# A change to a kernel

A Trainium2 kernel in raw Bass. Each change is traced through the code before it is run; then its result is given, and at the end why.

## The inputs

From the reference program:

~~~python
D_MODEL = 1024
BATCH = 1
SEQ = 512
DEPTH = 1
CHUNK = 64
MAX_STREAM_CHUNKS = 64
POOL_WINDOWS = (2, 4, 8, 16)
POOL_GROUPS = len(POOL_WINDOWS)
D_POOL = D_MODEL // 2
POOL_GW = D_POOL // POOL_GROUPS
D_CONV = D_MODEL // 2
CONV_WIDTH = 31
N_HEADS = 8
QK_NOPE = 64
QK_ROPE = 32
V_HEAD = 64
Q_LORA = 384
KV_LORA = 256
ROPE_THETA = 10000.0
Q_BLOCK = 128
N_BRANCH = 3
OFF_CONV = D_POOL
OFF_Q = OFF_CONV + 2 * D_CONV
OFF_KV = OFF_Q + Q_LORA
OFF_KR = OFF_KV + KV_LORA
OFF_GATE = OFF_KR + QK_ROPE
D_IN = OFF_GATE + N_BRANCH * D_MODEL
IN_SPLITS = (OFF_CONV, OFF_Q, OFF_KV, OFF_KR, OFF_GATE)
N_EXPERTS = 16
N_GROUPS = 4
EXPERTS_PER_GROUP = N_EXPERTS // N_GROUPS
TOPK_GROUPS = 1
TOP_K = 2
D_EXPERT = 512
MOE_BLOCK = 128
D_PLE = 256
DEEPNORM_ALPHA = (2 * DEPTH) ** 0.25
DEEPNORM_BETA = (8 * DEPTH) ** -0.25
LN_EPS = 1e-5
RMS_EPS = 1e-6
DEPTH_2 = 2
N_EVEN = (DEPTH_2 + 1) // 2
N_ODD = DEPTH_2 // 2
ALPHA = (2 * DEPTH_2) ** 0.25
BETA = (8 * DEPTH_2) ** -0.25
def setup_inputs(seed=0):
    out = dict(first_inputs(seed))
    for name, value in second_inputs(seed + 1).items():
        if name != "x":
            out[name + "_2"] = value
    return out
def setup_inputs(seed=0):
    import zlib
    import numpy as np
    out = dict(_drawn_inputs(seed))
    spreads = {}
    factors = {'conv_ln_b': 3.173,
     'q_norm_g': 5.097,
     'kv_norm_g': 4.255,
     'ssm_conv_b_2': 8.0,
     'ssm_d_2': 3.714,
     'ssm_norm_g_2': 8.0,
     'ffn_conv_b_2': 8.0}
    for name, (base, spread) in spreads.items():
        noise = np.random.default_rng([zlib.crc32(name.encode()), seed]).standard_normal(out[name].shape)
        drawn = base * np.exp(spread * noise) if base else spread * noise
        out[name] = jnp.asarray(drawn.astype(out[name].dtype))
    for name, factor in factors.items():
        out[name] = (out[name] * factor).astype(out[name].dtype)
    return out
~~~

## The kernel

This version passes the check below. Parts that the changes do not touch are left out, as marked.

~~~python
from contextlib import ExitStack
import numpy as np
import concourse.bass as bass
from concourse import mybir
F32 = mybir.dt.float32
I32 = mybir.dt.int32
ALU = mybir.AluOpType
ACT = mybir.ActivationFunctionType
AX = mybir.AxisListType
P = 128
S = 512
D = 1024
C8 = D // P
NT = S // P
NS = 4
SLAB = 8
# ... lines 17 to 22 left out
NB = (NEEDED + 1) // 2 * 2 + 2
# ... lines 24 to 43 left out
def starts(rows, k):
    out, at = {}, 0
# ... lines 46 to 51 left out
A0, _ = starts(AUX, 1)
# ... lines 53 to 67 left out
ES = 12
# ... lines 69 to 92 left out
def build(nc, w_stream, x, p, positions, par, cst, sel16, x_tok, y_slots, out):
    with ExitStack() as ctx:
        def sb(name, cols, dt=F32):
            return ctx.enter_context(nc.sbuf_tensor(name, [P, cols], dt))
        def sem(name):
            return ctx.enter_context(nc.semaphore(name))
        ring = sb("ring", NS * SLAB * P)
        Xt, Rt, SQt = sb("X", C8 * S), sb("R", C8 * S), sb("SQ", C8 * S)
        X, R, SQ = (t[:, :].rearrange("p (c s) -> p c s", s=S) for t in (Xt, Rt, SQt))
# ... lines 102 to 106 left out
        bank = [ctx.enter_context(nc.psum_tensor(f"bank{i}", [P, S], F32)) for i in range(8)]
# ... lines 108 to 112 left out
        e_mout, e_aout = [sem(f"e_mout{i}") for i in range(4)], [sem(f"e_aout{i}") for i in range(4)]
        m_full, a_full = sem("m_full"), sem("a_full")
# ... lines 115 to 127 left out
        merged = sem("merged")
# ... lines 129 to 134 left out
        xg_loaded, yo_sent = [sem(f"xg_loaded{n}") for n in range(2)], [sem(f"yo_sent{n}") for n in range(2)]
# ... lines 136 to 154 left out
        def ar(at, n, w=S, rows=slice(0, P)):
# ... lines 156 to 161 left out
        PW = ar(_m["PW"], 2, 528)
        CQ, CKV, KT = ar(_m["CQ"], 3), ar(_m["CKV"], 2), ar(_m["KT"], 2)
        KR, COS, SIN = (arena[:, _m[n]:_m[n] + S] for n in ("KR", "COS", "SIN"))
        RT, MSG, MG = ar(_m["RT"], 2), ar(_m["SG"], 2), ar(_m["MG"], 8)
        H0 = TAPS - 1
        XG, XST, YO = ar(_o["XG"], 2, D), ar(_o["XST"], 2 * C8, P), ar(_o["YO"], 2, D)
        SGB, ACTB, ACTT = (arena[:, _o[n]:_o[n] + S] for n in ("SGB", "ACTB", "ACTT"))
        PG, XTK, YG, MT = ar(_o["PG"], 8), ar(_o["XTK"], 4, D), ar(_o["YG"], 2 * NT, D), ar(_o["MT"], 4, D)
# ... lines 170 to 190 left out
        LAST = 3
        def gate_tile(b):
            return 4 * b - 2 if b else 0
        def down_tile(b, last=False):
            return 4 * b + (2 if last else 4)
# ... lines 196 to 201 left out
        def down_slab(b, last=False):
            return 12 * b + (8 if last else 16)
        ERING = arena[:, _o["MT"]:_o["MT"] + ES * SLAB * P]
# ... lines 205 to 212 left out
        DT, DTE, ACS, TK = (arena[:, _s[n]:_s[n] + S] for n in ("DTV", "DTE", "ACS", "TK"))
# ... lines 214 to 256 left out
        def pair_block(slab, q, k):
            at = ((slab + q // 2) % NS) * SLAB * P + (4 * (q % 2) + k) * P
# ... lines 259 to 279 left out
        def norm(name, c, src, dst, g, b, eps, fn=ACT.Identity, sq=SQ):
            NORMS[name] = dict(c=c, src=src, dst=dst, g=g, b=b, eps=eps, fn=fn, ln=b is not None, sq=sq, **total)
            total["centred"] += c if b is not None else 0
# ... lines 283 to 285 left out
        norm("qrms", 3, CQ, CQ, "q_norm_g", None, "rms_eps", sq=R)
        norm("kvrms", 2, CKV, CKV, "kv_norm_g", None, "rms_eps", sq=R[:, 4:8])
        norm("convln", 4, ZB[:, 8:12], ZB[:, 8:12], "conv_ln_g", "conv_ln_b", "ln_eps", ACT.Silu,
             sq=ar(_m["KH"] + 2048, 4))
        norm("grms0", 4, YY[:, 8:12], YY[:, 8:12], "ssm_norm_g", None, "ln_eps", sq=ZS)
        norm("grms1", 4, YY[:, 12:16], YY[:, 12:16], "ssm_norm_g", None, "ln_eps")
        RNORM = {name: dict(index=n, first=T0[stage] + {"sout": 4, "down0": -4, "down1": -4}.get(stage, 0), alpha=alpha)
                 for n, (name, stage, alpha) in enumerate((
                     ("ln1", "wout", ALPHA1), ("lnm0", "sout", ALPHA2), ("lnf0", "down0", ALPHA2),
# ... lines 295 to 300 left out
        def r_tile(name, m, h):
            return RNORM[name]["first"] + (m if m < 4 else m + 4 * h)
# ... lines 303 to 308 left out
        def norm_done(name, k=None):
            return NORMS[name]["scaled"] + (NORMS[name]["c"] if k is None else k + 1)
        def pg_tile(m, h=0):
            return T0["pg"] + m if m < 6 else T0["ple"] + 6 * h + m - 2
# ... lines 313 to 320 left out
        LN = {"ln_in": dict(index=0, src=X), "ln2": dict(index=1, src=R)}
# ... lines 322 to 328 left out
        def m_read(eng, t, i=None, per=0):
            eng.wait_ge(m_out[t % 4], lin(i, per // 4, t // 4 + 1))
        def a_read(eng, t, i=None, per=0):
            eng.wait_ge(a_out[t % 4], lin(i, per // 4, t // 4 + 1))
# ... lines 333 to 335 left out
            eng.wait_ge(e_afull, lin(i, 8, t + 1))
        def em_read(eng, t, i=None):
            eng.wait_ge(e_mout[t % 4], lin(i, 2, t // 4 + 1))
        def ea_read(eng, t, i=None):
# ... lines 340 to 345 stand in the diff
        def _(sp):
            for h in range(2):
                sp.dma_start(X[:, :, HALF[h]], x[:, HALF[h]].rearrange("(c p) s -> p c s", p=P))\
                    .then_inc(x_loaded[h], 16)
# ... lines 350 to 353 left out
            def load(slab, row, i=None, per=0):
                if slab >= NS:
                    sp.wait_ge(slab_used, lin(i, per, slab - NS + 1))
                src = w_stream[row] if isinstance(row, int) else w_stream[bass.ds(row, 1)].rearrange("o p n -> p (o n)")
                sp.dma_start(ring[:, (slab % NS) * SLAB * P:(slab % NS + 1) * SLAB * P], src)\
                    .then_inc(slab_full[slab % NS], 16)
            def run(first, last, back):
                rounds = (last - first) // NS
                with sp.Fori(0, rounds) as i:
                    for slab in range(first, first + NS):
                        load(slab, i * NS + (slab - back), i, NS)
                for slab in range(first + rounds * NS, last):
# ... lines 366 to 371 left out
            def expert(b, i=None, k=0):
                col = BEI[0:1, b:b + 1] if i is None else BEI[0:1, bass.ds(i * 2 + k, 1)]
                return sp.value_load(col, min_val=0, max_val=EXPERTS - 1)
            def loads(e, slab0, n, row0, i=None):
                for j in range(n):
# ... lines 377 to 380 left out
                    sp.dma_start(ERING[:, (slab % ES) * SLAB * P:(slab % ES + 1) * SLAB * P],
                                 w_stream[bass.ds(row, 1)].rearrange("o p n -> p (o n)"))\
                        .then_inc(e_full[slab % ES], 16)
            rounds = rounds_to_run(sp)
# ... lines 385 to 391 left out
            with sp.Fori(0, rounds) as i:
# ... lines 393 to 395 left out
            loads(expert(LAST, rounds, LAST), down_slab(LAST, True), 4, 8, rounds)
# ... lines 397 to 403 left out
        def _(pe):
            st = dict(n=0, b=0, pending=False)
            def weights(width=1, i=None, per=0):
# ... lines 407 to 410 left out
                at = ((st["n"] % NS) * SLAB + st["b"]) * P
                st["b"] += width
                if st["b"] == SLAB:
                    st["b"], st["n"] = 0, st["n"] + 1
                return ring[:, at:at + width * P]
            def signal(ins, final=None):
                if final is not None:
                    ins.then_inc(final, 1)
# ... lines 419 to 425 stand in the diff
                    w = weights(1, i, per_s)
                    if norm:
# ... lines 428 to 437 stand in the diff
                    body(i)
                assert st["n"] == n0 + slabs and st["b"] == 0
                st["n"] = n0 + slabs * rounds
            def stats(name, waits=(), between=None):
# ... lines 442 to 445 left out
                if n["ln"]:
# ... lines 447 to 453 left out
                    if between:
                        between()
# ... lines 456 to 462 left out
            def provisional_mean(name):
# ... lines 464 to 467 left out
                else:
                    m_read(pe, r_tile(name, 0, 0))
                pe.matmul(abank(t)[:, :], mean_p, R[:, 0], start=True, stop=True).then_inc(a_full, 1)
            def half_mean(name, h):
                t = A0[f"{name}_{h}"]
                if t >= 4:
                    a_read(pe, t - 4)
                pe.wait_ge(half_summed, 2 * LN[name]["index"] + h + 1)
                for n in range(2):
                    mm = pe.matmul(abank(t)[:, 0:H], mean_d, half_sums(h)[:, n], start=(n == 0),
                                   stop=(n == 1 and name == "ln_in"))
                if name == "ln2":
                    a_read(pe, t - 1)
                    for n in range(2):
                        mm = pe.matmul(abank(t)[:, 0:H], mean_d, R[:, 6 + n, HALF[h]], start=False, stop=(n == 1))
                mm.then_inc(a_full, 1)
            def half_mean_square(name, h):
                t = A0[f"{name}_{h}"] + 1
                if t >= 4:
                    a_read(pe, t - 4)
                pe.wait_ge(half_squared, 8 * LN[name]["index"] + 4 * h + 4)
                for n in range(2):
                    pe.matmul(abank(t)[:, 0:H], mean_d, SQ[:, 6 + n, HALF[h]], start=(n == 0), stop=False)
                pe.wait_ge(half_squares, 2 * LN[name]["index"] + h + 1)
                for n in range(2):
                    mm = pe.matmul(abank(t)[:, 0:H], mean_d, SQ[:, n, HALF[h]], start=False, stop=(n == 1))
                mm.then_inc(a_full, 1)
            def r_stats(name, h):
                t = A0[name] + 1 + 2 * h
                a_read(pe, t - 4)
                pe.wait_ge(r_sums, 2 * RNORM[name]["index"] + h + 1)
                pe.matmul(abank(t)[:, 0:H], mean_d, SUM[:, HALF[h]], start=True, stop=False)
                m_read(pe, r_tile(name, 7, h))
                pe.matmul(abank(t)[:, 0:H], mean_d, R[:, 7, HALF[h]], start=False, stop=True).then_inc(a_full, 1)
                a_read(pe, t - 3)
                pe.matmul(abank(t + 1)[:, 0:H], mean_d, SUMSQ[:, HALF[h]], start=True, stop=False)
                pe.wait_ge(r_squared, r_square(name, 7, h))
                pe.matmul(abank(t + 1)[:, 0:H], mean_d, square_of(7)[:, HALF[h]], start=False, stop=True)\
                    .then_inc(a_full, 1)
            def last_tiles(name, rhs, free=None):
                for h in range(2):
# ... lines 509 to 524 stand in the diff
            def four_by_halves(t0, name, between):
                n0 = st["n"]
                for h in range(2):
                    for j in range(4):
                        t, slab = t0 + j, n0 + j
                        if h == 0:
                            if t >= 4:
                                m_read(pe, t - 4)
                            pe.wait_ge(slab_full[slab % NS], 16 * (slab // NS + 1))
                        for k in range(C8):
                            if j == 0:
                                pe.wait_ge(*done(name, h, k))
                            at = ((slab % NS) * SLAB + k) * P
                            mm = pe.matmul(mbank(t)[:, HALF[h]], ring[:, at:at + P], X[:, k, HALF[h]],
# ... lines 539 to 543 left out
                        if (h, j) in between:
                            between[h, j]()
                st["n"] += 4
            def attention(name, first, second, third=None, fourth=None):
                a = ATT[name]
                K = a["K"]
                def scores(h, i=None):
                    pe.wait_ge(att_q, lin(i, 2, a["h0"] + h + 1))
                    for n in range(NT):
                        q, t = NT - 1 - n, T0[name] + 4 * h + n
                        m_read(pe, t - 4, i, 8)
                        k = a["KH"][0:K, h, 0:(q + 1) * P] if i is None else \
                            one(a["KH"][0:K, bass.ds(i * 2 + h, 1), 0:(q + 1) * P])
# ... lines 557 to 568 left out
                def values(h, i=None):
# ... lines 570 to 573 left out
                    for n, blocks in enumerate((((0, 0, 0), (1, 1, 512)),
                                                ((0, 2, 256), (1, 2, 640), (2, 2, 896), (3, 3, 1152)))):
                        t = values_tile(name, h, n)
                        for k, q, at in blocks:
                            cols = (2 * n + 2 - q) * P
                            for e in range(2):
                                mm = pe.matmul(abank(t)[64 * e:64 * e + 64, H - cols:H], a["VB"][:, 4 * e + k, :],
                                               a["PTS"][e][:, at:at + cols], start=(k == 0), stop=(k == 2 * n + 1))
# ... lines 582 to 606 left out
            def products_of(stage, norm, between=None):
# ... lines 608 to 626 left out
                def eight_products():
                    for h in range(2):
                        for n in range(4):
# ... lines 630 to 635 left out
                            for k in range(C8):
                                if n == 0:
                                    pe.wait_ge(*done(norm, h, k))
# ... lines 639 to 647 left out
                def begin(p, i, first=False):
# ... lines 649 to 658 left out
                def product(p, out, w, v, start, used=0, normed=False, between=None):
                    for n, k in enumerate(chunk_pairs(p)):
                        if normed:
                            pe.wait_ge(*done(norm, 0, 2 * k))
# ... lines 663 to 697 left out
            def seven_products(stage, norm, between):
                eight_products, begin, pair = products_of(stage, norm, between)
                eight_products()
                if stage in ("s_in", "fqk"):
                    if stage == "s_in":
                        sixteen_rows("dt", "w_dt")
                    else:
                        sixteen_rows("f", "w_f")
                    for p in range(2, PAIRS[stage]):
                        pair(p, None, p == 2)
                else:
                    pair(2, None, True)
                    pair(3, None)
                    with pe.Fori(2, FT // 2) as i:
                        pair(0, i)
                        pair(1, i)
                st["n"] += 2 * PAIRS[stage]
            Xr = [X[:, k] for k in range(C8)]
            pe.wait_ge(constants_loaded, 16)
            half_mean("ln_in", 0)
            half_mean_square("ln_in", 0)
            half_mean("ln_in", 1)
            four_by_halves(T0["in"], "ln_in", {(0, 1): lambda: half_mean_square("ln_in", 1)})
            tile(T0["in"] + 4, Xr)
# ... lines 722 to 729 left out
            for n in range(8):
                if n < 4:
                    st_tile_free(pe, "in", n)
                tile(T0["uq"] + n, [CQ[:, k] for k in range(3)], norm="qrms" if n == 0 else None)
            for n in range(4):
                tile(T0["uk"] + n, [CKV[:, k] for k in range(2)], norm="kvrms" if n == 0 else None)
# ... lines 736 to 752 left out
            eight_gates, begin_gates, pair_of_gates = products_of("gates", "ln_in")
# ... lines 754 to 765 left out
            for p in range(12):
                pair_of_gates(p, None, p == 0, p == 0)
                st["n"] += 2
                if p == 7:
                    stats("convln", [(merged, 1)], lambda: projections(7))
# ... lines 771 to 777 stand in the diff
                    a_read(pe, t - 4)
                for k in range(C8):
                    if q in (0, 2):
                        pe.wait_ge(*done("ln1", q // 2, k))
# ... lines 782 to 785 left out
            def x_by_token():
                for q in range(NT):
                    for half in range(2):
                        t = A0["xtok1"] + 2 * q + half
# ... lines 790 to 794 left out
            def stats_and_route():
                r_stats("ln1", 1)
# ... lines 797 to 802 left out
            def count():
                t = A0["count"]
# ... lines 805 to 814 left out
            def slot_table():
                t = A0["slots"]
                a_read(pe, t - 4)
                pe.wait_ge(slots_split, 9)
                for g in range(2 * NT):
                    mm = pe.matmul(abank(t)[:, 0:NB], LANE[:, g], INBLK[:, g], start=(g == 0), stop=(g == 2 * NT - 1))
# ... lines 821 to 828 stand in the diff
                for k, w_ in enumerate(lhs):
                    slab = slab0 + k // 2
# ... lines 831 to 837 stand in the diff
            def x_transposes(b, i=None):
                pe.wait_ge(xg_loaded[b % 2], lin(i, 16, 16 * (b // 2 + 1)))
                for n in range(3):
                    t = xt_tile(b) + n
                    if t >= 4:
                        ea_read(pe, t - 4, i)
                    for j in range(3 * n, min(3 * n + 3, C8)):
                        tr = pe.transpose(abank(t)[:, (j - 3 * n) * P:(j - 3 * n + 1) * P],
                                          XG[:, b % 2, j * P:(j + 1) * P], ident)
                    tr.then_inc(e_afull, 1)
            def act_transposes(b, i=None):
                t = actt_tile(b)
                em_read(pe, gate_tile(b) + 1, i)
                ea_read(pe, t - 4, i)
                for j in range(4):
                    tr = pe.transpose(abank(t)[:, j * P:(j + 1) * P], ACTB[:, j * P:(j + 1) * P], ident)
# ... lines 854 to 859 left out
            def down(b, i=None, last=False):
                ea_read(pe, actt_tile(b), i)
                for half in range(2):
                    wide(down_tile(b, last) + half, [ACTT[:, k * P:(k + 1) * P] for k in range(4)],
                         down_slab(b, last) + 2 * half, i)
            def block_of_slots(b, i=None):
                up(b, 0, i)
                act_transposes(b - 1, i)
# ... lines 868 to 881 stand in the diff
            block_of_slots(2)
            block_of_slots(3)
            rounds = rounds_to_run(pe)
            with pe.Fori(0, rounds) as i:
                block_of_slots(4, i)
# ... lines 887 to 896 stand in the diff
                p_chunks = [PLE[:, k] for k in range(2)]
                for j in range(6):
                    t = T0["ple"] + 4 + 6 * h + j
                    slab, block = (n0 + j, 0) if j < 2 else (n0 + 2, 2 * (j - 2))
                    m_read(pe, t - 4)
                    if h == 0 and block == 0:
                        pe.wait_ge(slab_full[slab % NS], 16 * (slab // NS + 1))
                    chunks = Xr if j < 2 else p_chunks
                    for k, v in enumerate(chunks):
                        at = ((slab % NS) * SLAB + block + k) * P
                        mm = pe.matmul(mbank(t)[:, 0:H], ring[:, at:at + P], v[:, HALF[h]],
# ... lines 908 to 917 stand in the diff
                for j in range(4):
                    t = A0[f"mout{h}"] + j
                    a_read(pe, t - 4)
                    for n in range(4):
# ... lines 922 to 926 left out
            ple_half(1, lambda: half_mean("ln2", 0))
            st["n"] += 3
            token_transposes(1)
            def sixteen_rows(name, w):
                t = A0[name]
                a_read(pe, t - 4)
                for k in range(C8):
# ... lines 934 to 941 stand in the diff
                    n, k = at // C8, at % C8
                    t = T0["sout"] + n
                    if k == 0 and n < 4:
                        st_tile_free(pe, "s_in", n)
                    elif k == 0:
                        m_read(pe, t - 4)
                    mm = pe.matmul(mbank(t)[:, :], weights(1), YY[:, k], start=(k == 0), stop=(n < 4 and k == C8 - 1))
                    signal(mm, m_full if n < 4 and k == C8 - 1 else None)
                first_done[0] += count
# ... lines 951 to 1096 left out
        def _(act):
# ... lines 1098 to 1171 left out
            def attention(name, early):
# ... lines 1173 to 1183 left out
                def transposed(h, n, i=None):
                    t, at, w = transposed_tile(name, h, n), (0, 512, 896)[n], (512, 384, 384)[n]
                    a_ready(act, t, i, 8)
                    act.activation(a["PTS"][h % 2][:, at:at + w], abank(t)[:, 0:w], ACT.Copy).then_inc(a_out[t % 4], 1)
                def output(h, n, i=None):
# ... lines 1189 to 1191 left out
                    act.activation(o, abank(t)[:, 0:H], ACT.Copy).then_inc(a_out[t % 4], 1)
# ... lines 1193 to 1230 left out
            def copies(stage, p, i=None):
                a, e, b, c = (st_bank(stage, n)[:, 0:H] for n in range(4))
                act.wait_ge(st_prod, st_at("prod", stage, p, 1, i))
                act.activation(b, a, ACT.Copy).then_inc(st_copy, 1)
                act.wait_ge(st_prod, st_at("prod", stage, p, 2, i))
                act.activation(PROD[stage], e, ACT.Copy).then_inc(st_copy, 1)
# ... lines 1237 to 1239 left out
                act.activation(c, b, ACT.Copy).then_inc(st_copy, 1)
# ... lines 1241 to 1261 left out
            act.activation(UP[:, 3, 16:16 + S], mbank(t)[:, :], ACT.Copy).then_inc(m_out[t % 4], 1)
# ... lines 1263 to 1286 left out
            def split_heads(dst, t, j, scale):
                m_ready(act, t)
                act.activation(dst[0:64, 2 * j], mbank(t)[0:64, :], ACT.Copy, scale=scale).then_inc(act_step, 1)
                act.activation(dst[0:64, 2 * j + 1], mbank(t)[64:128, :], ACT.Copy, scale=scale)\
# ... lines 1291 to 1295 left out
            def latent_values():
                for k in range(4):
                    t = A0["uv"] + k
                    a_ready(act, t)
                    act.activation(ATT["att"]["V"][:, k], abank(t)[:, :], ACT.Copy).then_inc(a_out[t % 4], 1)
# ... lines 1301 to 1307 left out
                act.dma_start(y_slots[LEAST:NB].rearrange("b p (c s) -> p b c s", s=S),
# ... lines 1309 to 1311 left out
            def gate_outputs(p):
# ... lines 1313 to 1316 left out
                outputs("gates", p, GS[:, g], GS[:, g + 1], fn=ACT.Sigmoid, bias1=bias[0], bias2=bias[1])
                act.wait_ge(st_sum, st_at("sum", "gates", p, 2))
                act.activation(GS[:, g + 1, H:S], GS[:, g + 1, H:S], ACT.Sigmoid, bias=bias[1]).then_inc(gate_done, 1)
            for p in range(12):
                if p == 8:
                    squares("convln")
                    normalise("convln", lambda: copies("gates", 8))
                else:
                    copies("gates", p)
                gate_outputs(p)
            residual_norm("ln1")
# ... lines 1328 to 1330 left out
            for q in range(NT):
                for half in range(2):
                    t = A0["xtok1"] + 2 * q + half
                    a_ready(act, t)
                    act.activation(XTK[:, q, half * S:(half + 1) * S], abank(t)[:, :], ACT.Copy)\
                        .then_inc(a_out[t % 4], 1)
            for n in range(4, 8):
                a_read(act, A0["xtok1"] + n)
            act.dma_start(x_tok.rearrange("(q p) d -> p q d", p=P), XTK).then_inc(xtok_sent, 16)
            def ple_gate(m, h=0):
                t, cs = pg_tile(m, h), HALF[h] if m >= 6 else slice(0, S)
                m_ready(act, t)
                act.activation(PG[:, m, cs], mbank(t)[:, 0:cs.stop - cs.start], ACT.Sigmoid).then_inc(m_out[t % 4], 1)
            for m in range(6):
                ple_gate(m)
            def silu(b, i=None):
                t = gate_tile(b)
# ... lines 1348 to 1367 stand in the diff
            silu(2)
            finish(1)
            silu(3)
            finish(2)
            rounds = rounds_to_run(act)
            with act.Fori(0, rounds) as i:
                silu(4, i)
                finish(3, i)
# ... lines 1376 to 1381 stand in the diff
            half_square("ln2", 0)
            ple_gate(7, 1)
            half_deviation("ln2", 0)
            half_scale_and_shift("ln2", 0)
            half_square("ln2", 1)
            half_deviation("ln2", 1)
            half_scale_and_shift("ln2", 1)
            def log1p_in(b, src_tile, bias):
# ... lines 1390 to 1392 left out
                act.activation(b[0:16, 5], abank(t)[64:80, :], ACT.Copy).then_inc(a_out[t % 4], 1)
# ... lines 1394 to 1399 left out
            def to_ends():
                act.wait_ge(dte, 1)
                for c in range(NT):
                    last = ACS[0:16, (c + 1) * P - 1:(c + 1) * P]
                    ins = act.activation(DTE[0:16, c * P:(c + 1) * P], ACS[0:16, c * P:(c + 1) * P], ACT.Exp,
                                         bias=last, scale=-1.0)
                ins.then_inc(a_neg, 1)
            def xbc_silu(t):
                act.wait_ge(xbc_conv, 4 + t + 1)
                act.activation(XBC[:, t], XA[:, t % 4], ACT.Silu, bias=pc("ssm_conv_b", t)).then_inc(xbc_done, 1)
            def z_silu(m):
                act.wait_ge(st_sum, st_at("sum", "s_in", 18 + m, 2))
                act.activation(ZS[:, 2 * m + 1, H:S], ZS[:, 2 * m + 1, H:S], ACT.Silu)
            act.activation(stat[0:16, 50:51], pc("a_log", 0, slice(0, 16)), ACT.Exp).then_inc(a_neg, 1)
            for n in range(4):
                act.wait_ge(st_prod, ST["s_in"]["prod"] + n + 1)
                act.activation((IN1, IN2)[n % 2][:, n // 2], st_bank("s_in", n)[:, :], ACT.Copy).then_inc(st_out, 1)
            for q in range(2, 12):
                copies("s_in", q)
# ... lines 1419 to 1426 left out
                free = (sc_in, q - 1) if q >= 2 else None
                outputs("s_in", q, IN1[:, q % 2], IN2[:, q % 2], free1=free, free2=free)
            for q in range(6):
                copies("s_in", 12 + q)
# ... lines 1431 to 1434 left out
                free = (xbc_conv, 4 + 2 * max(q - 1, 0))
                outputs("s_in", 12 + q, XP[:, n, 3:3 + S], XP[:, n + 1, 3:3 + S], free1=free, free2=free)
            for m in range(4):
                copies("s_in", 18 + m)
# ... lines 1439 to 1447 left out
            act.activation(TK[:, 0:192], abank(t)[:, 0:192], ACT.Copy).then_inc(a_out[t % 4], 1)
            for g in range(2):
                t = A0["btok"] + g
                a_ready(act, t)
                act.activation(BT[:, g], abank(t)[:, :], ACT.Copy).then_inc(a_out[t % 4], 1)
            for g in range(2):
                t = A0["cb"] + g
                a_ready(act, t)
                act.activation(CBS[:, g], abank(t)[:, :], ACT.Copy).then_inc(a_out[t % 4], 1)
            for n in range(6):
                t = A0["state"] + n
                a_ready(act, t)
                act.activation(SQ[:, n], abank(t)[:, :], ACT.Copy).then_inc(a_out[t % 4], 1)
# ... lines 1461 to 1477 left out
            def ffn(layer, after):
                stage = f"up{layer}"
                def silu(p, i):
                    k = 2 * ((p + 1) % 2) + 1
                    act.wait_ge(ffn_conv, lin(i, 4, 48 * layer + 4 + 2 * p))
                    act.activation(TF[:, k], TF[:, k], ACT.Silu).then_inc(ffn_silu, 1)
# ... lines 1484 to 1490 left out
                for n in range(4):
                    act.wait_ge(st_prod, ST[stage]["prod"] + n + 1)
                    act.activation(FP[:, n, 2:2 + S], st_bank(stage, n)[:, :], ACT.Copy).then_inc(st_out, 1)
# ... lines 1494 to 1502 left out
                act.activation(TF[:, 3], TF[:, 3], ACT.Silu).then_inc(ffn_silu, 1)
# ... lines 1504 to 1538 left out
            for q in range(NT):
                t = T0["fv"] + q
                m_ready(act, t)
                act.activation(ATT["fatt"]["V"][:, q, 0:S], mbank(t)[:, :], ACT.Copy).then_inc(m_out[t % 4], 1)
            def more_values():
                for q in range(NT):
                    t = A0["fv"] + q
                    a_ready(act, t)
                    act.activation(ATT["fatt"]["V"][:, q, S:2 * S], abank(t)[:, :], ACT.Copy).then_inc(a_out[t % 4], 1)
# ... lines 1548 to 1551 left out
        def _(dve):
            step = Count(dve_step)
            def sync():
                dve.wait_ge(dve_step, step.now())
            def norm_dve(name, between=None):
                n = NORMS[name]
                t = A0[name]
                if n["ln"]:
# ... lines 1560 to 1566 left out
                    dve.engine_nop().then_inc(a_out[t % 4], 1)
# ... lines 1568 to 1622 left out
            def sums_of_weights(stage, p, i=None):
                first, each = STAGE_SLABS[stage]
                slab = first + each * p
                def blocks(q, n=1):
                    at = ((slab + q // 2) % NS) * SLAB * P + (q % 2) * S
# ... lines 1628 to 1664 left out
            def sums_of_inputs(stage, norm):
                t0 = ST[stage]["inputs"]
                lo, hi = XE[:, :, :, 0:H], XE[:, :, :, H:S]
                dve.wait_ge(*done(norm, 1, 6))
                dve.tensor_tensor(TS[:, 0], lo[:, :, 0], hi[:, :, 0], ALU.subtract).then_inc(st_inputs, 1)
                dve.wait_ge(*done(norm, 1, 7))
# ... lines 1671 to 1676 left out
            def residual_norm(name, last_gate=None):
# ... lines 1678 to 1713 left out
                def variance(h):
# ... lines 1715 to 1719 left out
                    dve.engine_nop().then_inc(a_out[t % 4], 1)
# ... lines 1721 to 1737 left out
                def centre_tile(m, ready):
                    dve.tensor_tensor(R[:, m], R[:, m], abank(t0)[:, :], ALU.subtract).then_inc(ready, 1)
# ... lines 1740 to 1837 left out
            def half_centre(name, h):
# ... lines 1839 to 1844 left out
                dve.engine_nop().then_inc(a_out[t % 4], 1)
# ... lines 1846 to 1922 left out
            for k in range(2):
# ... lines 1924 to 1927 left out
                dve.engine_nop().then_inc(m_out[t % 4], 1)
# ... lines 1929 to 1958 left out
            def pool_mix(g):
# ... lines 1960 to 1967 left out
                for r in range(g + 1):
                    w = 1 << r
                    lo += w
                    dst = PW[:, r % 2]
# ... lines 1972 to 1988 left out
            for r in range(2):
# ... lines 1990 to 1996 left out
                m_read(dve, t)
                m_read(dve, t + 1)
# ... lines 1999 to 2005 left out
            def merge(n):
# ... lines 2007 to 2009 left out
                dve.wait_ge(st_out, st_at("out", "gates", p, 2 + n % 2))
# ... lines 2011 to 2015 left out
                if n < C8:
                    dve.tensor_tensor(MG[:, m], abank(t)[:, :], g, ALU.mult).then_inc(a_out[t % 4], 1)
                else:
                    dve.tensor_tensor(RT[:, m % 2], abank(t)[:, :], g, ALU.mult).then_inc(a_out[t % 4], 1)
                    a_read(dve, t)
                    step.inc(dve.tensor_tensor(MG[:, m], MG[:, m], RT[:, m % 2], ALU.add))
            sums_of_weights("gates", 0)
            for p in range(12):
# ... lines 2024 to 2028 left out
                third_sum("gates", p)
                fourth_output("gates", p, GS[:, 2 * (p % 2) + 1, H:S])
                if p < 7:
                    conv_taps(72 + 8 * p, 76 + 8 * p)
                if p == 6:
                    sync()
                    dve.engine_nop().then_inc(merged, 1)
                if p < 11:
                    sums_of_weights("gates", p + 1)
# ... lines 2038 to 2043 stand in the diff
            dve.wait_ge(y_filled, 16)
            residual_norm("ln1")
            a_read(dve, A0["route"])
            rb = part[:, PAR0["router_bias"]:PAR0["router_bias"] + 16]
# ... lines 2048 to 2087 left out
            t = A0["count"]
# ... lines 2089 to 2154 left out
            t = A0["slots"]
# ... lines 2156 to 2158 left out
            dve.engine_nop().then_inc(a_out[t % 4], 1)
            def x_evacuate(b, i=None):
                for n in range(3):
# ... lines 2162 to 2164 left out
                    at = C8 * (b % 2) + 3 * n
                    dve.tensor_copy(XST[:, at:at + w], abank(t)[:, 0:w * P].rearrange("p (k s) -> p k s", s=P))\
                        .then_inc(e_aout[t % 4], 1)
            def product(b, i=None):
                t = gate_tile(b) + 1
                em_read(dve, t - 1, i)
# ... lines 2171 to 2183 stand in the diff
                half_out(b - 1, i)
            x_evacuate(0)
            x_evacuate(1)
            product(0)
# ... lines 2188 to 2190 left out
            rounds = rounds_to_run(dve)
            with dve.Fori(0, rounds) as i:
                block_of_slots(4, i)
                block_of_slots(5, i)
            half_out(LAST, rounds, True)
            def ple(m, h=0):
                cs = slice(0, S) if m < 4 else HALF[h]
                t = pp_tile(m, h)
                m_read(dve, pg_tile(m, h))
# ... lines 2200 to 2202 left out
                m_read(dve, t)
                step.inc(dve.scalar_tensor_tensor(out=R[:, m, cs], in0=X[:, m, cs], scalar=ALPHA1, in1=PG[:, m, cs],
                                                  op0=ALU.mult, op1=ALU.add))
            def token_outputs(q):
                for n in range(2):
                    dve.wait_ge(yg_loaded[2 * q + n], 16)
                    y, w = YG[:, 2 * q + n], DWT[:, 4 * n + q:4 * n + q + 1]
                    if n == 0:
                        step.inc(dve.tensor_scalar(MT[:, q], y, w, None, ALU.mult))
                    else:
                        sync()
                        dve.scalar_tensor_tensor(out=MT[:, q], in0=y, scalar=w, in1=MT[:, q],
                                                 op0=ALU.mult, op1=ALU.add).then_inc(tok_sum, 1)
# ... lines 2216 to 2227 left out
                a_read(dve, t + 2)
                sync()
                dve.tensor_tensor(half_sums(h), half_sums(h), pairs(R, 2, h), ALU.add).then_inc(half_summed, 1)
                a_read(dve, t + 3)
# ... lines 2232 to 2240 stand in the diff
            token_outputs(2)
            half_centre("ln2", 0)
            half_add_squares("ln2", 0)
            token_outputs(3)
            half_inverse("ln2", 0)
# ... lines 2246 to 2248 left out
            half_centre("ln2", 1)
            half_add_squares("ln2", 1)
            half_inverse("ln2", 1)
# ... lines 2252 to 2291 left out
            sums_of_inputs("s_in", "ln2")
# ... lines 2293 to 2307 left out
                tiles_ready("s_in", m)
# ... lines 2309 to 2330 left out
                tiles_ready("s_in", 8 + m)
# ... lines 2332 to 2336 left out
                tiles_ready("s_in", 12 + q)
# ... lines 2338 to 2379 left out
            for j in range(C8):
                for h in (2 * j, 2 * j + 1):
# ... lines 2382 to 2391 left out
                    dve.engine_nop().then_inc(a_out[t % 4], 1)
# ... lines 2393 to 2520 left out
        def _(pool):
            def attention(name, values_there):
# ... lines 2523 to 2529 left out
                def columns(h, i=None):
                    if h >= 2 or i is not None:
                        a_ready(pool, values_tile(name, h - 2, 1), i, 8)
                    at = h * 64 if i is None else None
# ... lines 2534 to 2564 left out
            def gather(b, i=None):
# ... lines 2566 to 2569 left out
                if i is not None:
                    index = XIDX[:, b % 2:b % 2 + 1]
                    pool.tensor_copy(index, IDX[:, bass.ds(i * 2 + b, 1)]).then_inc(x_index, 1)
# ... lines 2573 to 2579 left out
            rounds = rounds_to_run(pool)
# ... lines 2581 to 2585 left out
            for n in range(2):
                pool.wait_ge(yo_sent[n], lin(rounds, 16, 32))
# ... lines 2588 to 2631 left out
def _stream(a):
# ... lines 2633 to 2651 left out
    for g, name in ((0, "pool_proj"), (2, "mla_proj"), (1, "conv_proj")):
        at = off[6] + g * D
# ... lines 2654 to 2662 left out
    for at in (0, 4 * D, 3 * D):
# ... lines 2664 to 2757 left out
def kernel(**inputs):
# ... lines 2759 to 2774 left out
    y_slots = nc.dram_tensor("y_slots", (NB, P, D), F32, kind="Internal").ap()
# ... lines 2776 to 2779 left out
~~~

## The check

Each version is built for the chip and then run in the instruction-level simulator with its race detector on. The run must end, and the outputs must be finite and agree with the reference within bounds. A version can fail by a data race, a semaphore race, a deadlock, NaN or inf, wrong values, a read of memory that it has not written, or a refusal by the build. The simulator fills memory that was never written with NaN and refuses most reads of bytes that still belong to an earlier tile.

## Change 1, to the kernel above

~~~diff
--- before.py
+++ after.py
@@ -340,6 +340,8 @@
             eng.wait_ge(e_aout[t % 4], lin(i, 2, t // 4 + 1))
         def mbank(t):
             return bank[t % 4]
+        def ebank(t):
+            return bank[(t + 1) % 4]
         def abank(t):
             return bank[4 + t % 4]
         @block.sync
@@ -419,7 +421,7 @@
                 elif st["pending"]:
                     ins.then_inc(slab_used, 1)
                     st["pending"] = False
-            def tile(t, rhs, i=None, per_t=0, per_s=0, norm=None, ready=None, width=S, within=None):
+            def tile(t, rhs, i=None, per_t=0, per_s=0, norm=None, ready=None, width=S, within=None, late=None):
                 if t >= 4:
                     m_read(pe, t - 4, i, per_t)
                 for k, r in enumerate(rhs):
@@ -428,10 +430,12 @@
                         pe.wait_ge(ln_done, norm_done(norm, k))
                     if ready:
                         pe.wait_ge(ready[0], ready[1] + k + 1)
+                    if late and k == len(rhs) - 1:
+                        pe.wait_ge(*late)
                     mm = pe.matmul(mbank(t)[:, 0:width], w, r, start=(k == 0), stop=(k == len(rhs) - 1))
                     signal(mm, m_full if k == len(rhs) - 1 else None)
-                    if within and k == 7:
-                        within()
+                    if within and k == within[0]:
+                        within[1]()
             def loop(rounds, tiles, slabs, body):
                 n0 = st["n"]
                 with pe.Fori(0, rounds) as i:
@@ -509,16 +513,17 @@
                     for m in range(4, C8):
                         if free and h == 0:
                             st_tile_free(pe, free, m - 4)
-                        between = (lambda: r_stats(name, 0)) if h == 1 and m == 4 else None
+                        between = (7, lambda: r_stats(name, 0)) if h == 1 and m == 4 else None
                         tile(r_tile(name, m, h), [r[:, HALF[h]] for r in rhs], width=H, within=between)
-            def out_tiles(name, rhs, free=None, ready=None, begin=None):
+            def out_tiles(name, rhs, free=None, ready=None, begin=None, late=None):
                 for m in range(4):
                     if free:
                         st_tile_free(pe, free, m)
                     if begin and m == 0:
                         begin()
                     else:
-                        tile(r_tile(name, m, 0), rhs, ready=ready if m == 0 else None)
+                        tile(r_tile(name, m, 0), rhs, ready=ready if m == 0 else None,
+                             late=late if m == 0 else None)
                     if m == 1:
                         provisional_mean(name)
                 last_tiles(name, rhs)
@@ -771,7 +776,7 @@
                 else:
                     projections(p)
             pe.wait_ge(merged, 2)
-            out_tiles("ln1", [MG[:, k] for k in range(C8)], "gates")
+            out_tiles("ln1", [MG[:, k] for k in range(C8)], "gates", late=(merged, 3))
             def route(q):
                 t = A0["route"]
                 if q == 0:
@@ -821,8 +826,6 @@
                 mm.then_inc(a_full, 1)
             four_by_halves(T0["pg"], "ln1", {(0, 0): stats_and_route, (0, 3): route_on, (1, 0): count,
                                              (1, 3): slot_table})
-            for m in range(4, 6):
-                tile(pg_tile(m), Xr)
             def wide(t, lhs, slab0, i=None):
                 if t >= 4:
                     em_read(pe, t - 4, i)
@@ -831,7 +834,7 @@
                     if k % 2 == 0:
                         pe.wait_ge(e_full[slab % ES], lin(i, 32, 16 * (slab // ES + 1)))
                     at = (slab % ES) * SLAB * P + (k % 2) * S
-                    mm = pe.matmul(bank[t % 4][:, :], w_, ERING[:, at:at + S], start=(k == 0), stop=(k == len(lhs) - 1))
+                    mm = pe.matmul(ebank(t)[:, :], w_, ERING[:, at:at + S], start=(k == 0), stop=(k == len(lhs) - 1))
                     if k % 2 == 0 and slab > 0:
                         mm.then_inc(e_used, 1)
                 mm.then_inc(e_mfull, 1)
@@ -868,14 +871,19 @@
                 x_transposes(b + 1, i)
                 up(b, 1, i)
                 down(b - 1, i)
-            for m in range(2, 6):
+            def first_transposes():
+                for n in range(6, C8):
+                    a_read(pe, A0["xtok1"] + n)
+                a_read(pe, A0["count"])
+                a_read(pe, A0["slots"])
+                x_transposes(0)
+            tile(pg_tile(4), Xr)
+            tile(pg_tile(5), Xr, within=(5, first_transposes))
+            for m in (2, 3):
                 m_read(pe, pg_tile(m))
-            for n in range(6, C8):
-                a_read(pe, A0["xtok1"] + n)
-            a_read(pe, A0["count"])
-            a_read(pe, A0["slots"])
-            x_transposes(0)
             up(0, 0)
+            for m in (4, 5):
+                m_read(pe, pg_tile(m))
             x_transposes(1)
             up(0, 1)
             block_of_slots(1)
@@ -887,10 +895,9 @@
                 block_of_slots(5, i)
             act_transposes(LAST, rounds)
             down(LAST, rounds, True)
-            for n in range(4):
-                em_read(pe, down_tile(LAST, True) - 2 + n, rounds)
             pe.wait_ge(p_loaded, 16)
             for m in range(4):
+                em_read(pe, down_tile(LAST, True) - 2 + (m + 2) % 4, rounds)
                 tile(pp_tile(m), [PLE[:, k] for k in range(2)])
             def ple_half(h, between=None):
                 n0 = st["n"]
@@ -908,10 +915,10 @@
                                        start=(k == 0), stop=(k == len(chunks) - 1))
                         if k == 0 and (j == 0 if h == 0 else j in (1, 2)):
                             mm.then_inc(slab_used, 1)
-                        if between and j == 0 and k == 3:
+                        if between and j == 0 and k == 6:
                             between()
                     mm.then_inc(m_full, 1)
-                    if h and j == 1:
+                    if h and j == 2:
                         half_mean_square("ln2", 0)
             def token_transposes(h):
                 pe.wait_ge(tok_sum, 2 * h + 2)
@@ -934,8 +941,8 @@
                     r = 64 * (k % 2)
                     mm = pe.matmul(abank(t)[r:r + 16, :], pmat(w, k, 16), X[:, k], start=(k < 2), stop=(k >= C8 - 2))
                 mm.then_inc(a_full, 1)
-            seven_products("s_in", "ln2", {(1, 3): lambda: half_mean("ln2", 1),
-                                            (2, 3): lambda: half_mean_square("ln2", 1)})
+            seven_products("s_in", "ln2", {(2, 0): lambda: half_mean("ln2", 1),
+                                            (3, 0): lambda: half_mean_square("ln2", 1)})
             first_done = [0]
             def sout_first(count):
                 for at in range(first_done[0], first_done[0] + count):
@@ -1348,20 +1355,24 @@
                 if b:
                     em_read(act, gate_tile(b - 1) + 1, i)
                 em_ready(act, t, i)
-                act.activation(SGB, bank[t % 4][:, :], ACT.Silu).then_inc(e_mout[t % 4], 1)
+                act.activation(SGB, ebank(t)[:, :], ACT.Silu).then_inc(e_mout[t % 4], 1)
+            def send(b, i=None, last=False):
+                t = down_tile(b, last)
+                em_read(act, t, i)
+                em_read(act, t + 1, i)
+                dst = y_slots[b] if i is None else y_slots[bass.ds(i * 2 + b, 1)].rearrange("o p d -> p (o d)")
+                act.dma_start(dst, YO[:, b % 2]).then_inc(yo_sent[b % 2], 16)
             def finish(b, i=None, last=False):
                 t = actt_tile(b)
                 ea_ready(act, t, i)
                 act.activation(ACTT, abank(t)[:, :], ACT.Copy).then_inc(e_aout[t % 4], 1)
+                if b:
+                    send(b - 1, i)
                 t = down_tile(b, last)
                 if b >= 2:
                     act.wait_ge(yo_sent[b % 2], lin(i, 16, 16 * (b // 2)))
                 em_ready(act, t, i)
-                act.activation(YO[:, b % 2, 0:S], bank[t % 4][:, :], ACT.Copy).then_inc(e_mout[t % 4], 1)
-                em_read(act, t, i)
-                em_read(act, t + 1, i)
-                dst = y_slots[b] if i is None else y_slots[bass.ds(i * 2 + b, 1)].rearrange("o p d -> p (o d)")
-                act.dma_start(dst, YO[:, b % 2]).then_inc(yo_sent[b % 2], 16)
+                act.activation(YO[:, b % 2, 0:S], ebank(t)[:, :], ACT.Copy).then_inc(e_mout[t % 4], 1)
             silu(0)
             silu(1)
             finish(0)
@@ -1376,6 +1387,7 @@
                 silu(5, i)
                 finish(4, i)
             finish(LAST, rounds, True)
+            send(LAST, rounds, True)
             ple_gate(6)
             ple_gate(7)
             ple_gate(6, 1)
@@ -2038,6 +2050,8 @@
                 if p == 7:
                     norm_dve("convln", lambda: (merge(14), merge(15)))
             merge(22)
+            sync()
+            dve.engine_nop().then_inc(merged, 1)
             merge(23)
             sync()
             dve.engine_nop().then_inc(merged, 1)
@@ -2171,13 +2185,13 @@
                 em_ready(dve, t, i)
                 if b:
                     ea_ready(dve, actt_tile(b - 1), i)
-                dve.tensor_tensor(ACTB, bank[t % 4][:, :], SGB, ALU.mult).then_inc(e_mout[t % 4], 1)
+                dve.tensor_tensor(ACTB, ebank(t)[:, :], SGB, ALU.mult).then_inc(e_mout[t % 4], 1)
             def half_out(b, i=None, last=False):
                 t = down_tile(b, last) + 1
                 if b >= 2:
                     dve.wait_ge(yo_sent[b % 2], lin(i, 16, 16 * (b // 2)))
                 em_ready(dve, t, i)
-                dve.tensor_copy(YO[:, b % 2, S:D], bank[t % 4][:, :]).then_inc(e_mout[t % 4], 1)
+                dve.tensor_copy(YO[:, b % 2, S:D], ebank(t)[:, :]).then_inc(e_mout[t % 4], 1)
             def block_of_slots(b, i=None):
                 x_evacuate(b + 1, i)
                 product(b, i)
@@ -2232,9 +2246,9 @@
             for m in range(4):
                 ple(m)
             token_outputs(0)
+            token_outputs(1)
             ple(4)
             ple(5)
-            token_outputs(1)
             ple(6)
             ple(7)
             ln2_add(0)
~~~

### Trace

1. The hunks in order.
 - `ebank(t)` = `bank[(t + 1) % 4]` is added.
 - `tile` gains `late`, and `within` becomes a pair.
 - `last_tiles` passes `(7, ...)`; `out_tiles` hands `late` to m = 0.
 - "ln1" passes `late=(merged, 3)`, and DVE adds a `merged` increment between merges 22 and 23.
 - pg tiles 4 and 5 move behind `wide`; `x_transposes(0)` runs inside tile 5; the `m_read` waits split into (2, 3) and (4, 5).
 - All expert main-bank accesses go to `ebank`.
 - The four `em_read` waits before the pp tiles are spread one per tile, in the order `(m + 2) % 4`.
 - ln2 statistics move within `ple_half` and `seven_products`.
 - `send` is split from `finish` and runs one block later.
 - `token_outputs(1)` moves before `ple(4)`.

2. `merged`. Printed increments: one at p == 6, the new one after `merge(22)`, one after `merge(23)`, giving 1, 2, 3. PE passes `pe.wait_ge(merged, 2)`, multiplies MG 0..6, and waits for 3 at k = 7. Could merge 23 touch an earlier chunk? The line defining `m` is left out. With 24 merges over 8 chunks and `if n < C8` writing `MG[:, m]`, m = n % 8 fits: 22 is chunk 6, 23 is chunk 7. `sync()` before the added nop covers the DVE writes so far. Tiles m = 1 and on follow the wait of 3 on PE. The other printed wait, `(merged, 1)`, is unaffected.

3. `within`. The one printed older caller becomes `(7, lambda ...)`, so `within[0]` is an int everywhere printed. The new caller runs `first_transposes` after k = 5 of pg tile 5. The transposes write `abank` 4..6 while the open group accumulates in a main bank. The skill's PSUM page says a `first_mm` clears only the bank that its output starts in, so the group survives. The four `a_read` waits on xtok1 6 and 7, count and slots all moved with it.

4. Can that new wait on `xg_loaded[0]` hang? The gather needs the slot table and the x_tok store. Both precede on PE (`slot_table` is inside `four_by_halves`) and on ACT (the store precedes `ple_gate`). Nothing printed there needs pg tile 5, so it closes.

5. Expert banks. Writers and readers: `wide`, `silu`, `product`, `finish` and `half_out` all use `ebank`. Tile 0 is bank 1, tile 1 bank 2, tile 2 bank 3, tile 3 bank 0. Reuse t to t-4 keeps the same residue, so `em_read(pe, t - 4, i)` still protects it; a loop trip advances eight tiles, so banks repeat.

6. Entry into the experts. `up(0, 0)` writes bank 1 after reads of pg 2 and 3 only; (4, 5) are waited for before `up(0, 1)`. Who last used bank 1? Let r = T0["pg"] % 4. Pg 2 sits in bank r+2, pg 3 in r+3, pg 4 in r, pg 5 in r+1. For r = 3 bank 1 is pg 2; for r = 2 it is pg 3; both are safe. For r = 0 or 1 it is pg 5 or 4, and nothing printed orders ACT's read with PE's write.

7. The tile table is left out. Later stages give uq 8, uk 4, att 32 and wout 12, 56 in all, a multiple of four. So r is the number of "in" tiles mod 4, and that number is not printed. The shift by one bank is of use for r = 3, where unshifted tile 0 would fall on pg 5; for r = 2 unshifted tile 0 would already fall on pg 2. This is an inference, not a closing line.

8. Exit. Tiles 12..15 lie in banks 1, 2, 3, 0. Pp 0 waits for 14, pp 1 for 15, pp 2 for 12, pp 3 for 13. With r = 3 and the ple tiles contiguous, pp 0..3 take banks 1, 2, 3, 0, so the pairing is not one to one. Pp 0 needs tile 12 read: ACT's `send(2, rounds)` waits for tiles 12 and 13 before ACT copies tile 14, so the wait for 14 carries both. Pp 1 needs 13, likewise carried. Pp 2 needs 14, waited for at m = 0; pp 3 needs 15, waited for at m = 1. All four close for r = 3. For r = 2, pp 0 would land on bank 0 with tile 15 unread, a race.

9. `send`. `finish(1)` sends 0, `finish(2)` sends 1. In the loop, `finish(3, i)` sends block 2i+2 and `finish(4, i)` sends 2i+3. After it, `finish(LAST, rounds, True)` sends 2 at `rounds`, and `send(LAST, rounds, True)` the last one. Each parity gets 2 + rounds sends, which matches Pool's `lin(rounds, 16, 32)`.

10. YO reuse: `finish(b)` overwrites `YO[:, b % 2]` after `yo_sent` ≥ 16·(b // 2). The send of b-2 was issued in `finish(b-1)`, earlier on ACT, so no self-wait. DVE's `half_out(b)` uses the same wait. `send(b-1)` waits for `half_out(b-1)`, which DVE runs in block b, while ACT's `finish(b)` needs the transposes PE makes in block b+1; no cycle. Tile numbers: `send(3, i)` uses 16 and 17, the last uses 14 and 15, as `down` writes them.

11. `token_outputs(1)` writes MT, which shares bytes with ERING. It still follows `ple(0..3)`, and those need pp tiles that PE makes after its last `down`. `yg_loaded` does not depend on `ple(4)`. The step counts follow code order.

12. ln2 in `ple_half`. `half_mean` after k = 6 instead of 3 is only later. `half_mean_square` at j = 2 waits for ACT's squares, issued before `ple_gate(7, 1)`, which needs only j = 1. No cycle.

13. Keys (2, 0) and (3, 0) in `seven_products`: the lookup lines are left out. Old keys (1, 3) and (2, 3) fit a pair (n, k) with n below 4 in the first half, and then the new keys exist and precede the second half that needs them. A key never met would leave the ln2 chain hanging; nothing printed shows that.

14. Weighing. The riskiest access is `up(0, 0)` into bank 1 after only pg 2 and 3 are read, together with the rotated waits at the exit. With r = 3 the first is closed by `for m in (2, 3): m_read(pe, pg_tile(m))`, the second by `send` preceding the copy of tile 14. Another residue would give a bank race, ranked first among the possible faults; the keys of step 13 come next. The printed lines fit r = 3 best, so a pass is the forecast.

Verdict before the run: it passes the check (chance of passing: 69 in 100).

### Result

The version failed with a data race.

~~~text
PsumBankConflict: PSUM bank conflict (core 0): PE WRITE(bank1) and the earlier Activation READ(bank1) both use PSUM bank 1, partitions 0-31, and nothing orders them: the earlier instruction is Activation instruction #309 and engine PE is only synchronized with Activation instructions through #308.
Prior Instruction I-7524 : ACT Activation wait:S[m_full]>=66 out=[dt.float32@arena_set+9728:[[32800, 128], [1, 512]]] in=[dt.float32@bank1_set:[[512, 128], [1, 512]], 0, 1, 0] func=ActivationFunctionType.Sigmoid  update:S[m_out1]++1
Current Instruction I-2694 :  PE Matmult wait:S[e_full0]>=16 out=[dt.float32@bank1_set:[[512, 128], [1, 512]]] in=[dt.float32@arena_set+17920:[[32800, 128], [1, 512]], dt.float32@arena_set+2048:[[32800, 128], [1, 128]]] start_tensor_calc=True stop_tensor_calc=False tile_size=(128, 128) tile_position=(0, 0) 
~~~

## Trying a fix

Step 6 found this race for r = 1: `m_full` >= 66 and `m_out1` give tile 65; #308 and #309 are pg 3 and pg 4 reads. PE's `e_full0` write in `up(0, 0)` needs pg 4 read first. Keeping the `ebank` mapping preserves the rotated exit waits.

~~~diff
--- before.py
+++ after.py
@@ -880,9 +880,8 @@
             tile(pg_tile(4), Xr)
             tile(pg_tile(5), Xr, within=(5, first_transposes))
-            for m in (2, 3):
+            for m in (2, 3, 4):
                 m_read(pe, pg_tile(m))
             up(0, 0)
-            for m in (4, 5):
-                m_read(pe, pg_tile(m))
+            m_read(pe, pg_tile(5))
             x_transposes(1)
             up(0, 1)
~~~

Expert tile 0 now follows the pg 4 read in bank 1, and tile 1 still follows the pg 5 read in bank 2. At the exit, tiles 14, 15, 12 and 13 then likely match the banks of pp 0 to 3. ACT reads pg 4 before any expert work, so the wait closes, and no count changes. The later ln2 moves and hidden lookup keys remain the main risk. Chance of passing: 78 in 100.

The patched version passed the check.

The run confirms the added wait: the race is gone and nothing later fails; the patched version was not run on a chip. The patch cures the fault. It gives up letting `up(0, 0)` start while pg 4 is unread; the overlap with the read of pg 5 stays. That the exit waits match their banks rests partly on the left-out tile table, as the forecast's "likely" admits. No run tested the ln2 moves or the new keys alone.

## Why change 1 failed

The rule is the checker's, given in the message and matched by the Trainium skill's page "PSUM — Partial Sum Buffer": two engines may not use one bank and quadrant unordered.

Before the change, `for m in range(2, 6)` waited for all four pg reads ahead of the first expert write.

On a chip nothing orders the failing pair either. By the same page an overlap raises `PSUM_COLLISION` and spoils the read. Pg 5's matmuls lie between, so whether it strikes on a given run is not known.

The trace in hindsight. Step 6 reached the fault: "For r = 0 or 1 it is pg 5 or 4". Step 7 then preferred r = 3 because of a supposed purpose of the shift, and step 14 rested the forecast on that; its sentence "The printed lines fit r = 3 best" is false.

The message gives r = 1 (61 mod 4). Two printed places pointed there. Step 7 counted 56 later tiles; the five visible "in" tiles, `four_by_halves` and `tile(T0["in"] + 4, Xr)`, make 61. Lines 722 to 729 and the tile table are left out, so that count alone was a pointer and not a proof. And the exit wait `(m + 2) % 4` names tiles 14, 15, 12, 13, in banks 3, 0, 1, 2. Those are the banks of pp 0 to 3 if they start at tile 67, after six pg tiles from 61.

Step 8 saw that r = 3 left the pairing "not one to one" and explained that away. With r = 1 each pp tile would wait for exactly its own bank, so step 8's race for r = 2 does not arise. The keys doubted in step 13 stand unchanged in the patched version, which passed.

To carry over. When a bank map is rotated and a group of read waits is split around the first write, compute the bank of each tile and check that the last read of that bank is ordered before the write, by its own wait or by one that carries it. If the table is left out and other waits in the change pair one to one under only one residue, count that as evidence for the residue; it is not proof, because a wait can also be carried by another.
